# A change to a kernel

A Trainium2 kernel in raw Bass for eight cores. Each change is traced through the code before it is run; then its result is given, and at the end why.

## The inputs

From the reference program:

~~~python
D_MODEL = 1024
BATCH = 8
SEQ = 2048
DEPTH = 2
CHUNK = 64
Q_BLOCK = 128
N_A = DEPTH // 2
N_B = DEPTH - N_A
CONV_W = 3
N_HEADS = 8
QK_NOPE = 128
QK_ROPE = 64
V_HEAD = 128
Q_LORA = 384
KV_LORA = 256
D_FF = 2816
ROPE_THETA = 10000.0
EPS = 1e-6
NEG_INF = -1e30
MAX_POS_OFFSET = 8192
kernel_name = 'yoco_shortconv_mla_convffn'
def setup_inputs(seed: int = 0) -> dict:
    key = jax.random.key(seed)
    ks = jax.random.split(key, 32)
    f32 = jnp.float32
    resid = (2 * DEPTH) ** -0.5
    def w(k, shape, fan_in, extra=1.0):
        return jax.random.normal(k, shape, f32) * (fan_in ** -0.5) * extra
    def gain(k, shape):
        return 1.0 + 0.02 * jax.random.normal(k, shape, f32)
    x = jax.random.normal(ks[0], (BATCH, SEQ, D_MODEL), f32)
    offsets = jax.random.randint(ks[1], (BATCH, 1), 0, MAX_POS_OFFSET, dtype=jnp.int32)
    positions = offsets + jnp.arange(SEQ, dtype=jnp.int32)[None, :]
    return {
        'x': x,
        'positions': positions,
        'attn_norm': gain(ks[2], (DEPTH, D_MODEL)),
        'ffn_norm': gain(ks[3], (DEPTH, D_MODEL)),
        'final_norm': gain(ks[4], (D_MODEL,)),
        'sc_w_in': w(ks[5], (N_A, D_MODEL, 3 * D_MODEL), D_MODEL),
        'sc_conv_w': w(ks[6], (N_A, CONV_W, D_MODEL), CONV_W),
        'sc_w_out': w(ks[7], (N_A, D_MODEL, D_MODEL), D_MODEL, resid),
        'kv_in_norm': gain(ks[8], (D_MODEL,)),
        'w_dkv': w(ks[9], (D_MODEL, KV_LORA), D_MODEL),
        'kv_latent_norm': gain(ks[10], (KV_LORA,)),
        'w_kr': w(ks[11], (D_MODEL, QK_ROPE), D_MODEL),
        'w_uk': w(ks[12], (KV_LORA, N_HEADS * QK_NOPE), KV_LORA),
        'w_uv': w(ks[13], (KV_LORA, N_HEADS * V_HEAD), KV_LORA),
        'w_dq': w(ks[14], (N_B, D_MODEL, Q_LORA), D_MODEL),
        'q_latent_norm': gain(ks[15], (N_B, Q_LORA)),
        'w_uq': w(ks[16], (N_B, Q_LORA, N_HEADS * (QK_NOPE + QK_ROPE)), Q_LORA),
        'w_o': w(ks[17], (N_B, N_HEADS * V_HEAD, D_MODEL), N_HEADS * V_HEAD, resid),
        'ffn_w_up': w(ks[18], (DEPTH, D_MODEL, 2 * D_FF), D_MODEL),
        'ffn_conv_w': w(ks[19], (DEPTH, CONV_W, D_FF), CONV_W),
        'ffn_conv_b': 0.02 * jax.random.normal(ks[20], (DEPTH, D_FF), f32),
        'ffn_w_down': w(ks[21], (DEPTH, D_FF, D_MODEL), D_FF, resid),
    }
~~~

## The kernel

This version passes the check below. Parts that the changes do not touch are left out, as marked.

~~~python
import contextlib
import math
import numpy as np
import concourse.bass as bass
import concourse.mybir as mybir
from concourse.bass_utils import run_bass_kernel_spmd
F32 = mybir.dt.float32
BF16 = mybir.dt.bfloat16
I32 = mybir.dt.int32
ALU = mybir.AluOpType
AF = mybir.ActivationFunctionType
S = 2048
D = 1024
NTT = 4
TT = 512
DFF = 2816
NHC = 22
GRP = 4
NHEAD = 8
EPS = 1e-6
SCALE = 192.0 ** -0.5
TWO_PI = 2.0 * math.pi
C_ATTN = 0
C_FFN = 16
C_FINAL = 32
C_KVIN = 40
C_KVLAT = 48
C_QLAT = 50
C_SCW = 56
C_FCW = 80
C_FCB = 212
C_INVF = 256
C_SIGN = 257
C_BIAS = 258
C_NCOL = 264
SAME_ENG_SYNC = True
class Res:
    __slots__ = ("name", "last_w", "readers")
    def __init__(self, name):
        self.name = name
        self.last_w = None
        self.readers = []
class Op:
    __slots__ = ("eng", "fn", "deps", "dma", "signal", "seq", "waits", "idx")
class Prog:
    ENGS = ("pe", "act", "dve", "pool", "sp")
    def __init__(self):
        self.ops = []
    def add(self, eng, fn, r=(), w=(), dma=None):
        op = Op()
        op.eng = eng
        op.fn = fn
        op.dma = dma
        op.idx = len(self.ops)
        op.signal = False
        op.seq = None
        deps = {}
        for res in r:
            if res.last_w is not None:
                deps[res.last_w] = True
        for res in w:
            if res.last_w is not None:
                deps[res.last_w] = True
            for rd in res.readers:
                deps.setdefault(rd, False)
        deps.pop(op.idx, None)
        op.deps = deps
        for res in r:
            res.readers.append(op.idx)
        for res in w:
            res.last_w = op.idx
            res.readers = []
        self.ops.append(op)
        return op
    def emit(self, nc, block, stack):
# ... lines 76 to 107 left out
        esem = {e: stack.enter_context(nc.semaphore("s_" + e)) for e in self.ENGS}
        dsem = {k: stack.enter_context(nc.semaphore("d_%s" % (k,))) for k in dma_cnt}
        waited = {e: {} for e in self.ENGS}
        per_eng = {e: [] for e in self.ENGS}
        for op, lst in zip(ops, need):
# ... lines 113 to 118 left out
            for key, val in ws.items():
                if waited[op.eng].get(key, 0) >= val:
                    continue
                waited[op.eng][key] = val
                out.append((dsem[key[1]] if key[0] == "d" else esem[key[1]], val))
            op.waits = out
            per_eng[op.eng].append(op)
        def run(eng_name):
            def body(e):
                for op in per_eng[eng_name]:
                    for sem, val in op.waits:
                        e.wait_ge(sem, val)
                    if op.fn is None:
                        continue
                    ins = op.fn(e)
                    if op.dma is not None:
                        ins.then_inc(dsem[op.dma], 16)
                    elif op.signal:
                        ins.then_inc(esem[eng_name], 1)
            return body
        block.tensor(run("pe"))
# ... lines 140 to 144 left out
class Buf:
    BLK = 512
    def __init__(self, nc, stack, name, nbytes):
        self.nbytes = nbytes
        self.h = stack.enter_context(nc.sbuf_tensor("sb_" + name, [128, nbytes // 2], BF16))
        self.b16 = self.h[:, :]
        self.f32 = self.h[:, :].bitcast(F32)
        self.i32 = self.h[:, :].bitcast(I32)
        self.blocks = [Res("%s_%d" % (name, i)) for i in range((nbytes + self.BLK - 1) // self.BLK)]
    def at(self, off, n, dt=BF16, p=(0, 128)):
        sz = 2 if dt == BF16 else 4
        assert off % sz == 0 and off + n * sz <= self.nbytes
        base = self.b16 if dt == BF16 else (self.f32 if dt == F32 else self.i32)
        ap = base[p[0]:p[1], off // sz: off // sz + n]
        return View(ap, self.blocks[off // self.BLK: (off + n * sz + self.BLK - 1) // self.BLK])
class View:
    __slots__ = ("ap", "res")
    def __init__(self, ap, res):
        self.ap = ap
        self.res = res
def flat(items):
    out = []
    for it in items:
        if isinstance(it, (list, tuple)):
            out.extend(flat(it))
        elif isinstance(it, View):
            out.extend(it.res)
        else:
            out.append(it)
    return out
class BankPool:
    def __init__(self, ids):
        self.ids = list(ids)
        self.i = 0
    def next(self):
        b = self.ids[self.i % len(self.ids)]
        self.i += 1
        return b
    def resize(self, n):
        b = self.ids[(self.i - 1) % len(self.ids)] if self.i else -1
        self.ids = list(range(n))
        self.i = (b + 1) % n if b < n else 0
def build(stop_after=None):
    nc = bass.Bass("TRN2", target_bir_lowering=False)
    prog = Prog()
    def add(eng, fn, r=(), w=(), dma=None):
        return prog.add(eng, fn, r=flat(r), w=flat(w), dma=dma)
    def dram(name, shape, dt, kind="ExternalInput"):
        return nc.dram_tensor(name, shape, dt, kind=kind).ap()
    xT_d = dram("xT", [NTT, 128, 8 * TT], F32)
    pos_d = dram("pos", [128, S], I32)
    cst_d = dram("cst", [128, C_NCOL], F32)
    cb_d = dram("cb", [128, 256], F32)
    win_d = dram("w_in", [8, 128, 8 * 3 * 128], F32)
    wout_d = dram("w_out", [8, 128, 8 * 128], F32)
# ... lines 200 to 207 left out
    wo_d = dram("w_o", [8, 128, 8 * 128], F32)
    out_d = dram("outT", [NTT, 128, 8 * TT], F32, kind="ExternalOutput")
    with contextlib.ExitStack() as stack:
        def buf(name, nbytes):
            return Buf(nc, stack, name, nbytes)
        K = 1024
        h = buf("h", 64 * K)
        A = buf("A", 32 * K)
        B = buf("B", 32 * K)
        W1 = buf("W1", 4 * K)
        W2 = buf("W2", 12 * K)
        W3 = buf("W3", 12 * K)
        W4 = buf("W4", 16 * K)
        Dg = buf("Dg", 512 + 8 * K)
        E = buf("E", 19 * K)
        cstb = buf("cst", 4 * C_NCOL)
        cbb = buf("cb", 512)
        sq = buf("sq", 4 * K)
        rsb = buf("rs", 2 * K)
        hal = buf("hal", 64)
        banks = [stack.enter_context(nc.psum_tensor("ps%d" % i, [128, TT], F32)) for i in range(8)]
        PS = [Res("PS%d" % i) for i in range(8)]
        HAL = [Res("HAL%d" % j) for j in range(8)]
        CST = Res("CST")
        CB = Res("CB")
        EPSC = Res("EPSC")
        OUT = [Res("OUT%d" % i) for i in range(16)]
        cst = cstb.f32
        ones = cbb.b16[:, 0:128]
        Jm = cbb.b16[:, 128:256]
        mb = BankPool(range(6))
        nb = BankPool([6, 7])
        def ccol(i):
            return cst[:, i:i + 1]
        ccol_eps = ccol(C_NCOL - 1)
        def H(c, tt, n=1):
            return h.at((tt * 8 + c) * 2 * K, n * TT, F32)
        def As(c, tt):
            return A.at((tt * 8 + c) * K, TT)
        def Bs(r, tt):
            return B.at((r * 4 + tt) * K, TT)
        def wdma(view, in_ap, key, rear=None):
            ap = view.ap if rear is None else rear(view.ap)
            add("pool", lambda e: e.dma_start(out=ap, in_=in_ap, max_dma_last_dim=4096), w=[view], dma=key)
        def sdma(view, in_ap, key, r=()):
            add("sp", lambda e: e.dma_start(out=view.ap, in_=in_ap), r=r, w=[view], dma=key)
        def mm_group(bank, pairs, rres):
            n = len(pairs)
            def fn(e):
                ins = None
                for i, (l, r) in enumerate(pairs):
                    ins = e.matmul(banks[bank][:, :], l, r, start=(i == 0), stop=(i == n - 1))
                return ins
            add("pe", fn, r=rres, w=[PS[bank]])
        sqi = [0]
        class Norm:
            def __init__(self, chunks, src, gcol, dst, nfeat, rs, pool=nb):
                self.pool = pool
                self.n, self.src, self.gcol, self.dst, self.nfeat, self.rs = chunks, src, gcol, dst, nfeat, rs
                self.bank = None
                self.pending = []
            def sq(self, c, n):
                s_ = sqi[0] % 2
                sqi[0] += 1
                v = sq.at(s_ * 2 * K, n * TT)
                s = self.src(c, n)
                add("act", lambda e: e.activation(out=v.ap, in_=s.ap, func=AF.Square), r=[s], w=[v])
                self.pending.append((c, n, v))
            def mm(self):
                if self.bank is None:
                    self.bank = self.pool.next()
                bank = self.bank
                c, n, v = self.pending.pop(0)
                for i in range(n):
                    add("pe", lambda e, i=i: e.matmul(banks[bank][:, :], ones, v.ap[:, i * TT:(i + 1) * TT],
                                                      start=(c + i == 0), stop=(c + i == self.n - 1)),
                        r=[v, CB], w=[PS[bank]])
            def sqmm(self, c, n):
                self.sq(c, n)
                self.mm()
            def fin(self):
                bank, rs = self.bank, self.rs
                add("act", lambda e: e.activation(out=rs.ap, in_=banks[bank][:, :], func=AF.Ln, bias=ccol_eps,
                                                  scale=1.0 / self.nfeat), r=[PS[bank], EPSC], w=[rs])
                add("act", lambda e: e.activation(out=rs.ap, in_=rs.ap, func=AF.Exp, scale=-0.5), r=[rs], w=[rs])
            def scale(self, c):
                s, d, rs = self.src(c, 1), self.dst(c), self.rs
                if self.gcol is None:
                    add("dve", lambda e: e.tensor_tensor(out=d.ap, in0=s.ap, in1=rs.ap, op=ALU.mult),
                        r=[s, rs], w=[d])
                else:
                    add("dve", lambda e: e.scalar_tensor_tensor(
                        out=d.ap, in0=s.ap, scalar=ccol(self.gcol + c), in1=rs.ap, op0=ALU.mult, op1=ALU.mult),
                        r=[s, rs, CST], w=[d])
        rs_h = rsb.at(0, TT, F32)
        def hnorm(tt, gcol, dst):
            return Norm(8, lambda c, n: H(c, tt, n), gcol, lambda c: dst(c, tt), float(D), rs_h)
        add("sp", lambda e: e.dma_start(out=cst[:, :], in_=cst_d[:, :]), w=[CST], dma="cst")
        wdma(View(cbb.b16[:, :], [CB]), cb_d[:, :], "cb")
        for q4 in range(4):
            sdma(H(2 * q4, 0, 2), xT_d[0, :, q4 * 1024:(q4 + 1) * 1024], "x0_%d" % q4)
        add("dve", lambda e: e.memset(ccol_eps, EPS), r=[CST], w=[EPSC])
        def resid(bank, oc, tt):
            hv = H(oc, tt)
            add("dve", lambda e: e.tensor_tensor(out=hv.ap, in0=banks[bank][:, :], in1=hv.ap, op=ALU.add),
                r=[PS[bank], hv], w=[hv])
        def closing(norm, n):
            out = [[] for _ in range(n)]
            def f0():
                norm.mm()
                norm.sq(6, 2)
            def f1():
                norm.mm()
                norm.fin()
            out[0].append(f0)
            out[1].append(f1)
            for c in range(8):
                out[2 + c * (n - 2) // 8].append(lambda c=c: norm.scale(c))
            return out
        def merged(*lists):
            n = max(len(x) for x in lists)
            return [[f for x in lists if i < len(x) for f in x[i]] for i in range(n)]
        def play(fill, i):
            if i < len(fill):
                for f in fill[i]:
                    f()
        def out_tiles(tt, groups, norm, fill=(), sums=(4, 6)):
            for oc in range(8):
                pairs, rr = groups(oc, tt)
                bank = mb.next()
                mm_group(bank, pairs, rr)
                resid(bank, oc, tt)
                play(fill, oc)
                if oc in sums:
                    norm.mm()
                if oc in (3, 5, 7):
                    norm.sq(oc - 3, 2)
        def wout_panel(oc):
            return W4.at(oc * 2 * K, 1024)
        def proj_groups(src):
            def g(oc, tt):
                p = wout_panel(oc)
                wv = p.ap.rearrange("p (k n) -> p k n", k=8)
                return [(wv[:, k, :], src(k, tt).ap) for k in range(8)], [p] + [src(k, tt) for k in range(8)]
            return g
        def mixer0():
            norms = [hnorm(tt, C_ATTN, As) for tt in range(NTT)]
            slots = [W2.at(0, 3072), W2.at(6 * K, 3072), W3.at(0, 3072), W3.at(6 * K, 3072)]
            slot_of = [0, 1, 2, 3, 0, 1, 0, 1]
            def win(j, after=()):
                view = slots[slot_of[j]]
                add("pool", lambda e: e.dma_start(out=view.ap, in_=win_d[j], max_dma_last_dim=4096), r=after,
                    w=[view], dma="win%d" % slot_of[j])
            def xin(tt, after):
                sdma(H(0, tt, 8), xT_d[tt], "x%d" % tt, r=after)
            win(0, [H(0, 0, 2)])
            win(1, [H(4, 0, 2)])
            xin(1, [slots[0]])
            win(2, [slots[1]])
            win(3, [H(0, 1)])
            xin(2, [slots[2]])
            xin(3, [slots[3]])
            wo_view = W4.at(0, 8 * 1024)
            wo3 = wout_d.rearrange("o p n -> p o n")
            add("pool", lambda e: e.dma_start(out=wo_view.ap.rearrange("p (o n) -> p o n", o=8), in_=wo3,
                                              max_dma_last_dim=4096), r=[H(0, NTT - 1)], w=[wo_view], dma="wo0")
            cnt = [0]
            def unit(j, tt, fill=(), paced=False):
                it = cnt[0]
                cnt[0] += 1
                slot = slots[slot_of[j]]
                wv = slot.ap.rearrange("p (k t n) -> p k t n", k=8, t=3)
                bc, bu, bb = mb.next(), mb.next(), mb.next()
                arr = [As(k, tt) for k in range(8)]
                if paced:
                    for k in range(8):
                        for which, bank in ((1, bc), (2, bu), (0, bb)):
                            add("pe", lambda e, k=k, which=which, bank=bank: e.matmul(
                                banks[bank][:, :], wv[:, k, which, :], arr[k].ap, start=(k == 0), stop=(k == 7)),
                                r=[slot, arr[k]], w=[PS[bank]])
                if paced:
                    for f in fill:
                        f()
                for gi, (which, bank) in enumerate(() if paced else ((1, bc), (2, bu), (0, bb))):
                    mm_group(bank, [(wv[:, k, which, :], arr[k].ap) for k in range(8)], [slot] + arr)
                    for f in fill[gi:gi + 1]:
                        f()
                csb = E.at((it % 2) * 2 * K, TT, F32)
                y = E.at((2 + it % 2) * 2 * K, TT, F32)
                m0 = 512 + (it % 3) * 2560
                m = Dg.at(m0, TT, F32)
                mh = Dg.at(m0 - 8, 2, F32)
                ml = Dg.at(m0 + 2040, 2, F32)
                hj = hal.f32[:, 2 * j:2 * j + 2]
                if tt == 0:
                    add("dve", lambda e: e.memset(mh.ap, 0.0), w=[mh])
                else:
                    add("dve", lambda e: e.tensor_copy(out=mh.ap, in_=hj), r=[HAL[j]], w=[mh])
                add("act", lambda e: e.copy(out=csb.ap, in_=banks[bc][:, :]), r=[PS[bc]], w=[csb])
                add("dve", lambda e: e.tensor_tensor(out=m.ap, in0=banks[bu][:, :], in1=csb.ap, op=ALU.mult),
                    r=[PS[bu], csb], w=[m])
                if tt < NTT - 1:
                    add("dve", lambda e: e.tensor_copy(out=hj, in_=ml.ap), r=[ml], w=[HAL[j]])
                def tap(k):
                    return Dg.at(m0 - 8 + 4 * k, TT, F32)
                t0 = tap(0)
                add("dve", lambda e: e.tensor_scalar(out=y.ap, in0=t0.ap, scalar1=ccol(C_SCW + j), scalar2=None,
                                                     op0=ALU.mult), r=[t0, CST], w=[y])
                for k in (1, 2):
                    tk = tap(k)
                    add("dve", lambda e, k=k, tk=tk: e.scalar_tensor_tensor(
                        out=y.ap, in0=tk.ap, scalar=ccol(C_SCW + k * 8 + j), in1=y.ap,
                        op0=ALU.mult, op1=ALU.add), r=[tk, CST, y], w=[y])
                z = Bs(j, tt)
                add("dve", lambda e: e.tensor_tensor(out=z.ap, in0=banks[bb][:, :], in1=y.ap, op=ALU.mult),
                    r=[PS[bb], y], w=[z])
            def squares(n):
                return [lambda c=c: n.sqmm(c, 2) for c in (0, 2, 4, 6)]
            def finish(n):
                n.fin()
                for c in range(8):
                    n.scale(c)
            for f in squares(norms[0]):
                f()
            finish(norms[0])
            no = lambda: None
            def spread(n):
                sc = lambda *cs: (lambda: [n.scale(c) for c in cs])
                q = squares(n)
                return [[q[0], q[1], q[2]], [lambda: (q[3](), n.fin()), no, sc(0, 1, 2, 3)], [no, no, sc(4, 5, 6, 7)], []]
            unit(0, 0, paced=True)
            unit(1, 0)
            for f in squares(norms[1]):
                f()
            finish(norms[1])
            unit(0, 1, paced=True)
            unit(1, 1)
            unit(2, 0)
            unit(2, 1)
            q = squares(norms[2])
            unit(3, 0, [q[0], q[1], q[2]])
            sc2 = lambda *cs: (lambda: [norms[2].scale(c) for c in cs])
            unit(3, 1, [lambda: (q[3](), norms[2].fin()), no, sc2(0, 1, 2, 3)])
            sc2(4, 5, 6, 7)()
            f = spread(norms[3])
            unit(0, 2, f[0], paced=True)
            for j in range(1, 4):
                unit(j, 2, f[j])
            for j in range(4):
                unit(j, 3)
                if j < 2:
                    win(j + 4)
            mb.resize(8)
            for j in range(4, 8):
                for tt in range(NTT):
                    unit(j, tt)
                if j + 2 < 8:
                    win(j + 2)
            mb.resize(6)
            return proj_groups(Bs)
        def ffn(l, opening, closing_):
            groups = [(g0, min(g0 + GRP, NHC)) for g0 in range(0, NHC, GRP)]
            last = len(groups) - 1
            def up_slot(j):
                return W3.at((j % 3) * 4 * K, 2048)
            def dn_slot(gi, n):
                return W4.at((gi % 2) * 8 * K, n * 1024)
            def up_dma(j):
                wdma(up_slot(j), wup_d[l, j], "wup%d" % (j % 3))
            def dn_dma(gi):
                g0, g1 = groups[gi]
                n = g1 - g0
                wdma(dn_slot(gi, n), wdn_d[l, g0:g1].rearrange("j p n -> p j n"), "wdn%d" % (gi % 2),
                     lambda ap: ap.rearrange("p (j n) -> p j n", j=n))
            cnt = [0]
# ... lines 483 to 486 left out
            def drain_silu():
                while slag:
                    slag.pop(0)()
            def drain_lag():
                while lag:
                    lag.pop(0)()
            def up(j, tt, after_first=None, downs=()):
# ... lines 494 to 497 left out
                arr = [As(k, tt) for k in range(8)]
                bg, bv = mb.next(), mb.next()
                mm_group(bg, [(wv[:, k, 0, :], arr[k].ap) for k in range(8)], [slot] + arr)
                if after_first is not None:
                    after_first()
                mm_group(bv, [(wv[:, k, 1, :], arr[k].ap) for k in range(8)], [slot] + arr)
# ... lines 504 to 506 left out
                ab = Bs(((j // GRP) % 2) * 4 + j % GRP, tt)
                add("act", lambda e: e.copy(out=g.ap, in_=banks[bg][:, :]), r=[PS[bg]], w=[g])
                def tap(k):
                    return Dg.at(512 + tt * 2 * K - 8 + 4 * k, TT, F32)
# ... lines 511 to 519 left out
                def silu():
                    add("act", lambda e: e.activation(out=s.ap, in_=y.ap, func=AF.Silu,
                                                      bias=ccol(C_FCB + l * NHC + j)), r=[y, CST], w=[s])
# ... lines 523 to 527 left out
                def gate():
                    add("dve", lambda e: e.tensor_tensor(
                        out=ab.ap, in0=banks[bv][:, :], in1=s.ap, op=ALU.mult), r=[PS[bv], s], w=[ab])
# ... lines 531 to 536 left out
                for _ in range(2):
                    if fillers:
                        fillers.pop(0)()
            def dn_pairs(gis, oc, tt):
                pairs, rr = [], []
                for gi in gis:
                    g0, g1 = groups[gi]
                    slot = dn_slot(gi, g1 - g0)
                    wv = slot.ap.rearrange("p (j n) -> p j n", j=g1 - g0)
                    rr.append(slot)
                    for jj in range(g1 - g0):
                        ab = Bs((gi % 2) * 4 + jj, tt)
                        rr.append(ab)
                        pairs.append((wv[:, jj, oc * 128:(oc + 1) * 128], ab.ap))
                return pairs, rr
            def down(gi, tt, oc):
                pairs, rr = dn_pairs([gi], oc, tt)
                bank = mb.next()
                mm_group(bank, pairs, rr)
                resid(bank, oc, tt)
# ... lines 557 to 588 left out
        def up_prefetch(l):
            for j in range(3):
                wdma(W3.at(j * 4 * K, 2048), wup_d[l, j], "wup%d" % j)
        def opened(norm):
            def f():
                norm.mm()
                norm.sqmm(6, 2)
                norm.fin()
                for c in range(8):
                    norm.scale(c)
            return f
# ... lines 600 to 607 left out
        RTk = B.at(26 * K, TT)
        def wuq_slot(s_):
            return W4.at(4 * K + s_ * 3 * K, 1536)
        def ckv(c, tt):
            return Dg.at((c * 4 + tt) * K, TT)
        def kr(tt):
            return W2.at(8 * K + tt * K, TT)
        def cq(c, tt):
            return W3.at((c * 4 + tt) * K, TT)
        def fold(dst, stage_off, ncol, gcol):
            for k in range(8):
                s = W2.at(stage_off + k * ncol * 4, ncol, F32)
                d = View(dst.ap[:, k * ncol:(k + 1) * ncol], dst.res)
                add("pool", lambda e, s=s, d=d, k=k: e.tensor_scalar(
                    out=d.ap, in0=s.ap, scalar1=ccol(gcol + k), scalar2=None, op0=ALU.mult), r=[s, CST], w=[d])
# ... lines 623 to 634 left out
                def first(pi_=pi_, sl=sl, a=a):
                    sdma(pi_, pos_d[:, sl], "pos")
                    add("dve", lambda e: e.tensor_scalar(out=a.ap, in0=pi_.ap, scalar1=ccol(C_INVF), scalar2=None,
                                                         op0=ALU.mult), r=[pi_, CST], w=[a])
# ... lines 639 to 655 left out
        def ffn0_at(gi, fillers):
            if gi == 0:
                sdma(W2.at(0, 2048, F32), wdkv_d[:, :], "kv0")
                sdma(W2.at(8 * K, 1024, F32), wkr_d[:, :], "kv1")
            elif gi == 1:
                fold(wdkv, 0, 256, C_KVIN)
                fold(wkr, 8 * K, 128, C_KVIN)
                sdma(W2.at(0, 3072, F32), wdq_d[:, :], "kv2")
            elif gi == 2:
                fold(wdq, 0, 384, C_ATTN + 8)
            elif gi == 3:
                fillers.extend(rope_args())
        rope_cnt = [0]
        rs_q = B.at(28 * K, TT, F32)
        rs_k = B.at(30 * K, TT, F32)
        def ffn0_tail(groups):
            def sines():
                for tt in range(NTT):
                    t = T0(tt)
                    add("act", lambda e, t=t: e.activation(out=t.ap, in_=t.ap, func=AF.Sin, bias=ccol(C_BIAS),
                                                           scale=ccol(C_SIGN)), r=[t, CST], w=[t])
# ... lines 677 to 682 left out
            krw = wkr.ap.rearrange("p (k n) -> p k n", k=8)
            def kvq(tt, fill=()):
                arr = [As(k, tt) for k in range(8)]
                base = (E, 0) if tt % 2 == 0 else (B, 16 * K)
                def raw(c, n=1):
                    return base[0].at(base[1] + c * 2 * K, n * TT, F32)
                nq = Norm(3, lambda c, n: raw(2 + c, n), C_QLAT, lambda c: cq(c, tt), 384.0, rs_q, mb)
                nk = Norm(2, raw, C_KVLAT, lambda c: ckv(c, tt), 256.0, rs_k, mb)
                def grp(w, wv, c, dst):
                    bank = mb.next()
                    mm_group(bank, [(wv[:, k, c * 128:(c + 1) * 128], arr[k].ap) for k in range(8)], [w] + arr)
                    add("act", lambda e: e.copy(out=dst.ap, in_=banks[bank][:, :]), r=[PS[bank]], w=[dst])
# ... lines 695 to 710 left out
                def j_sum():
                    b2 = mb.next()
                    add("pe", lambda e: e.matmul(banks[b2][:, :], Jm, tb.ap, start=True, stop=True),
                        r=[tb, CB], w=[PS[b2]])
                    add("dve", lambda e: e.tensor_copy(out=kt.ap[0:64, :], in_=banks[b2][0:64, :]),
                        r=[PS[b2]], w=[kt])
                def first():
                    nq.mm()
                    nk.sq(0, 2)
                    nq.fin()
                def second():
                    nk.mm()
                    nk.fin()
                    j_sum()
# ... lines 725 to 746 left out
            def kr_copy():
                add("sp", lambda e: e.dma_start(out=kr1.ap[hi, :], in_=kr0.ap[lo, :]), r=[kr0], w=[kr1], dma="kr1")
            return lat + [[kr_copy]]
        def mla(lat):
            def pt(i):
                return E.at(i * K, TT)
# ... lines 753 to 765 left out
            QN, KN, VH = 0, 1, 2
            def part(hd, r, lo=0, n=S):
                return B.at(((hd % 2) * 3 + r) * 4 * K + lo * 2, n)
            def qrope(pr, lo=0, n=S):
                return B.at(24 * K + (pr % 2) * 4 * K + lo * 2, n)
            def copy_out(eng, bank, dst):
                if eng == "act":
                    add("act", lambda e: e.copy(out=dst.ap, in_=banks[bank][:, :]), r=[PS[bank]], w=[dst])
                else:
                    add("dve", lambda e: e.tensor_copy(out=dst.ap, in_=banks[bank][:, :]), r=[PS[bank]], w=[dst])
            def wq_of(pr):
                slot = wuq_slot(pr % 2)
                return slot, slot.ap.rearrange("p (k n) -> p k n", k=3)
            def p_qn(hd, tt, pool, eng="dve"):
                slot, wq = wq_of(hd // 2)
                c0 = (hd % 2) * 128
                bank = pool.next()
                mm_group(bank, [(wq[:, k, c0:c0 + 128], cq(k, tt).ap) for k in range(3)],
                         [slot] + [cq(k, tt) for k in range(3)])
                copy_out(eng, bank, part(hd, QN, tt * TT, TT))
            def p_k(hd, tt, pool, eng="dve"):
                bank = pool.next()
                mm_group(bank, [(wukv[:, k, hd * 128:(hd + 1) * 128], ckv(k, tt).ap) for k in range(2)],
                         [wuk] + [ckv(k, tt) for k in range(2)])
                copy_out(eng, bank, part(hd, KN, tt * TT, TT))
            def p_v(hd, tt, pool, eng="dve"):
                bank = pool.next()
                cv = [ckv(k, tt) for k in range(2)]
                def fn(e):
                    ins = None
                    for kb4 in range(4):
                        for k in range(2):
                            ins = e.matmul(banks[bank][:, kb4 * 128:(kb4 + 1) * 128],
                                           cv[k].ap[:, kb4 * 128:(kb4 + 1) * 128],
                                           wuvv[:, k, hd * 128:(hd + 1) * 128], start=(k == 0), stop=(k == 1))
                    return ins
                add("pe", fn, r=[wuv] + cv, w=[PS[bank]])
                copy_out(eng, bank, part(hd, VH, tt * TT, TT))
            def p_rope(pr, tt, which, pool):
                slot, wq = wq_of(pr)
                bank = pool.next()
                c0 = 256 + 128 * which
                mm_group(bank, [(wq[:, k, c0:c0 + 128], cq(k, tt).ap) for k in range(3)],
                         [slot] + [cq(k, tt) for k in range(3)])
                tab = E.at(10 * K + tt * 2 * K, TT, F32) if which == 0 else T0(tt)
                t = (t1, t2)[which]
                add("dve", lambda e: e.tensor_tensor(out=t.ap, in0=banks[bank][:, :], in1=tab.ap, op=ALU.mult),
                    r=[PS[bank], tab], w=[t])
                if which == 1:
                    d = qrope(pr, tt * TT, TT)
                    add("dve", lambda e: e.tensor_tensor(out=d.ap, in0=t1.ap, in1=t2.ap, op=ALU.add),
                        r=[t1, t2], w=[d])
            def head_pieces(hd, tts, pool, eng="dve"):
                out = []
                for tt in tts:
                    for f in (p_k, p_qn, p_v):
                        out.append(lambda f=f, tt=tt: f(hd, tt, pool, eng if f is not p_v else "dve"))
                return out
            def rope_pieces(pr, tts, pool):
                return [lambda tt=tt, w_=w_: p_rope(pr, tt, w_, pool) for tt in tts for w_ in (0, 1)]
            def wuq_next(pr):
                return lambda: wdma(wuq_slot(pr % 2), wuq_d[pr], "wa%d" % (2 + pr % 2))
            def emit_S(hd, qt, kb):
                q0 = qt * TT
                d = kb - 4 * qt
                c0 = 128 * d if d > 0 else 0
                sbk = sb_.next()
                Kh = part(hd, KN, kb * 128, 128)
                kx = (kr0, kr1)[hd % 2]
                kx = View(kx.ap[:, kb * 128:(kb + 1) * 128], kx.res[kb // 2:kb // 2 + 1])
                qn, qr = part(hd, QN, q0 + c0, TT - c0), qrope(hd // 2, q0 + c0, TT - c0)
                def fn(e):
                    e.matmul(banks[sbk][:, c0:TT], Kh.ap, qn.ap, start=True, stop=False)
                    return e.matmul(banks[sbk][:, c0:TT], kx.ap, qr.ap, start=False, stop=True)
                add("pe", fn, r=[Kh, kx, qn, qr], w=[PS[sbk]])
                return sbk
            cur = {}
            todo = []
            def emit_rest(hd, qt, kb, sbk):
                nkb = 4 * qt + 4
                d = kb - 4 * qt
                c0 = 128 * d if d > 0 else 0
                if kb == 0:
                    cur["ob"], cur["lb"] = ob_.next(), lb_.next()
                ob, lb = cur["ob"], cur["lb"]
                if d < 0:
                    p = pt(pt_cnt[0] % 3)
                    pt_cnt[0] += 1
                    add("act", lambda e: e.activation(out=p.ap, in_=banks[sbk][:, :], func=AF.Exp, scale=SCALE),
                        r=[PS[sbk]], w=[p])
                else:
                    p = pt(3 + d)
                    add("act", lambda e: e.activation(out=p.ap[:, c0 + 64:TT], in_=banks[sbk][:, c0 + 64:TT],
                                                      func=AF.Exp, scale=SCALE), r=[PS[sbk]], w=[p])
                    add("act", lambda e: e.activation(out=p.ap[0:64, c0:c0 + 64], in_=banks[sbk][0:64, c0:c0 + 64],
                                                      func=AF.Exp, scale=SCALE), r=[PS[sbk]], w=[p])
                first, last = (kb == 0), (kb == nkb - 1)
                Vh = part(hd, VH, kb * 128, 128)
                add("pe", lambda e: e.matmul(banks[ob][:, c0:TT], Vh.ap, p.ap[:, c0:TT], start=first, stop=last),
                    r=[Vh, p], w=[PS[ob]])
                add("pe", lambda e: e.matmul(banks[lb][:, c0:TT], ones, p.ap[:, c0:TT], start=first, stop=last),
                    r=[CB, p], w=[PS[lb]])
                if last:
                    dst = As(hd, qt)
                    def ln():
                        add("act", lambda e: e.activation(out=rs2.ap, in_=banks[lb][:, :], func=AF.Ln),
                            r=[PS[lb]], w=[rs2])
                    def inv():
                        add("act", lambda e: e.activation(out=rs2.ap, in_=rs2.ap, func=AF.Exp, scale=-1.0),
                            r=[rs2], w=[rs2])
                        add("dve", lambda e: e.tensor_tensor(out=dst.ap, in0=banks[ob][:, :], in1=rs2.ap,
                                                             op=ALU.mult), r=[PS[ob], rs2], w=[dst])
                    todo.extend([None, ln, None, inv])
            t01 = head_pieces(0, (0, 1), mb, "act")
            head = (t01[:5] + rope_pieces(0, (0,), mb) + t01[5:] + rope_pieces(0, (1,), mb)
                    + head_pieces(0, (2,), mb, "act"))
            for i, p in enumerate(head):
                p()
                play(lat, i)
            steps = [(hd, qt, kb) for hd in range(NHEAD) for qt in range(NTT) for kb in range(4 * qt + 4)]
            LOOK = 2
            early, late = head_pieces(0, (3,), mb_) + rope_pieces(0, (2, 3), mb_), []
            sq_ = []
            for j in range(LOOK):
                sq_.append(emit_S(*steps[j]))
            for i, (hd, qt, kb) in enumerate(steps):
                k = i % 40
                if k == 0:
                    nxt = hd + 1
                    late = head_pieces(nxt, range(NTT), mb_) if nxt < NHEAD else []
                    if nxt % 2 == 0 and nxt < NHEAD:
                        late += rope_pieces(nxt // 2, (0, 1), mb_)
                    elif nxt // 2 + 2 < NHEAD // 2:
                        late.append(wuq_next(nxt // 2 + 2))
                    n_early, n_late = len(early), len(late)
                    if hd == NHEAD - 1:
                        for oc in range(8):
                            wdma(wout_panel(oc), wo_d[oc], "wo%d" % oc)
                        up_prefetch(1)
                sbk = sq_.pop(0)
                if i + LOOK < len(steps):
                    sq_.append(emit_S(*steps[i + LOOK]))
                if k < 10:
                    while n_early and n_early - len(early) < (k + 1) * n_early / 9 and early:
                        early.pop(0)()
                    if not n_early and n_late - len(late) < (k + 1) * n_late / 37 and late:
                        late.pop(0)()
                else:
                    lim = (k + 1) * n_late / 37 if not n_early else (k - 9) * n_late / 28
                    while n_late - len(late) < lim and late:
                        late.pop(0)()
                if k == 39:
                    nxt = hd + 1
                    early = rope_pieces(nxt // 2, (2, 3), mb_) if nxt % 2 == 0 and nxt < NHEAD else []
                emit_rest(hd, qt, kb, sbk)
                if todo:
                    f = todo.pop(0)
                    if f is not None:
                        f()
            for t_ in todo:
                if t_ is not None:
                    t_()
            return proj_groups(As)
        def ffn1_tail(groups):
            norms = [hnorm(tt, C_FINAL, H) for tt in range(NTT)]
            def store(tt):
                add("sp", lambda e: e.dma_start(out=out_d[tt], in_=H(0, tt, 8).ap), r=[H(0, tt, 8)], w=[OUT[tt]],
                    dma="o%d" % tt)
            for tt in range(NTT):
                out_tiles(tt, groups, norms[tt], closing(norms[tt - 1], 8) if tt else ())
                if tt > 0:
                    store(tt - 1)
            norms[3].mm()
            norms[3].sqmm(6, 2)
            norms[3].fin()
            for c in range(8):
                norms[3].scale(c)
                if c % 2 == 1:
                    v = H(c - 1, 3, 2)
                    add("sp", lambda e, c=c, v=v: e.dma_start(out=out_d[3, :, (c - 1) * TT:(c + 1) * TT], in_=v.ap),
                        r=[v], w=[OUT[4 + c]], dma="o3_%d" % c)
            add("sp", None, r=OUT, w=[])
        def proj_stage(groups, gcol):
            norms = [hnorm(tt, gcol, As) for tt in range(NTT)]
            for tt in range(NTT):
                out_tiles(tt, groups, norms[tt], closing(norms[tt - 1], 8) if tt else ())
            return opened(norms[3])
        g = mixer0()
        up_prefetch(0)
        op = proj_stage(g, C_FFN)
        lat = ffn(0, op, {"at": ffn0_at, "tail": ffn0_tail})
        g = mla(lat)
        op = proj_stage(g, C_FFN + 8)
        ffn(1, op, {"tail": ffn1_tail})
        with nc.Block() as block:
            prog.emit(nc, block, stack)
    nc._prog_stats = prog.stats
    return nc
def _kchunk(w):
    K, N = w.shape
    return np.ascontiguousarray(w.reshape(K // 128, 128, N).transpose(1, 0, 2))
def _prep_shared(inp):
# ... lines 968 to 970 left out
    def put(col, vec):
        n = vec.shape[0] // 128
        cst[:, col:col + n] = vec.reshape(n, 128).T
    for l in range(2):
        put(C_ATTN + l * 8, inp["attn_norm"][l])
        put(C_FFN + l * 8, inp["ffn_norm"][l])
    put(C_FINAL, inp["final_norm"])
    put(C_KVIN, inp["kv_in_norm"])
    put(C_KVLAT, inp["kv_latent_norm"])
# ... lines 980 to 984 left out
    for l in range(2):
        put(C_FCB + l * NHC, inp["ffn_conv_b"][l])
    half = 32
    inv_freq = (1.0 / (np.float32(10000.0) ** (np.arange(half, dtype=f) / np.float32(half)))).astype(f)
    cst[:, C_INVF] = inv_freq[np.arange(128) % 32]
    sign = np.ones(128, f)
    sign[64:96] = -1.0
    cst[:, C_SIGN] = sign
    cst[0:64, C_BIAS] = np.float32(math.pi / 2)
    sh["cst"] = cst
    cb = np.zeros((128, 256), f)
    cb[:, 0:128] = 1.0
    pp = np.arange(128)
    cb[:, 128:256] = (pp[:, None] % 64 == pp[None, :] % 64).astype(f)
    sh["cb"] = cb
    w_in = _kchunk(inp["sc_w_in"][0])
    w_in = w_in.reshape(128, 8, 3, 8, 128).transpose(3, 0, 1, 2, 4)
    sh["w_in"] = np.ascontiguousarray(w_in).reshape(8, 128, 8 * 3 * 128)
    def panels(w):
        t = _kchunk(w).reshape(128, 8, 8, 128).transpose(2, 0, 1, 3)
        return np.ascontiguousarray(t).reshape(8, 128, 8 * 128)
# ... lines 1006 to 1024 left out
def _prep_core(inp, b):
    x = inp["x"][b]
    xT = np.ascontiguousarray(x.T.reshape(8, 128, NTT, TT).transpose(2, 1, 0, 3)).reshape(NTT, 128, 8 * TT)
    pos = np.ascontiguousarray(np.broadcast_to(inp["positions"][b].astype(np.int32)[None, :], (128, S)))
    return {"xT": xT, "pos": pos}
_NC_CACHE = []
def run(inputs, trace=False):
    inp = {k: np.asarray(v) for k, v in inputs.items()}
    if not _NC_CACHE:
        _NC_CACHE.append(build())
    nc = _NC_CACHE[0]
    sh = _prep_shared(inp)
    in_maps = []
    for b in range(8):
        m = dict(sh)
        m.update(_prep_core(inp, b))
        in_maps.append(m)
    res = run_bass_kernel_spmd(nc, in_maps, core_ids=list(range(8)), trace=trace)
    outs = []
    for b in range(8):
        oT = np.asarray(res.results[b]["outT"]).reshape(NTT, 128, 8, TT)
        outs.append(oT.transpose(0, 3, 2, 1).reshape(S, D))
    return np.stack(outs).astype(np.float32), res
def kernel(**inputs):
    out, _ = run(inputs)
    return out
~~~

## The check

Each version is built for the chip and then run in the instruction-level simulator with its race detector on. The run must end, and the outputs must be finite and agree with the reference within bounds. A version can fail by a data race, a semaphore race, a deadlock, NaN or inf, wrong values, a read of memory that it has not written, or a refusal by the build. The simulator fills memory that was never written with NaN and refuses most reads of bytes that still belong to an earlier tile.

## Change 1, to the kernel above

~~~diff
--- before.py
+++ after.py
@@ -230,6 +230,7 @@
         HAL = [Res("HAL%d" % j) for j in range(8)]
         CST = Res("CST")
         CB = Res("CB")
+        ONE = Res("ONE")
         EPSC = Res("EPSC")
         OUT = [Res("OUT%d" % i) for i in range(16)]
         cst = cstb.f32
@@ -261,7 +262,8 @@
             add("pe", fn, r=rres, w=[PS[bank]])
         sqi = [0]
         class Norm:
-            def __init__(self, chunks, src, gcol, dst, nfeat, rs, pool=nb):
+            def __init__(self, chunks, src, gcol, dst, nfeat, rs, pool=nb, wid=TT):
+                self.wid = wid
                 self.pool = pool
                 self.n, self.src, self.gcol, self.dst, self.nfeat, self.rs = chunks, src, gcol, dst, nfeat, rs
                 self.bank = None
@@ -269,49 +271,53 @@
             def sq(self, c, n):
                 s_ = sqi[0] % 2
                 sqi[0] += 1
-                v = sq.at(s_ * 2 * K, n * TT)
+                W = self.wid
+                v = sq.at(s_ * 2 * K, n * W)
+                vo = v.ap if W == TT else v.ap.rearrange("p (n w) -> p n w", n=n)
                 s = self.src(c, n)
-                add("act", lambda e: e.activation(out=v.ap, in_=s.ap, func=AF.Square), r=[s], w=[v])
+                add("act", lambda e: e.activation(out=vo, in_=s.ap, func=AF.Square), r=[s], w=[v])
                 self.pending.append((c, n, v))
             def mm(self):
                 if self.bank is None:
                     self.bank = self.pool.next()
                 bank = self.bank
                 c, n, v = self.pending.pop(0)
+                W = self.wid
                 for i in range(n):
-                    add("pe", lambda e, i=i: e.matmul(banks[bank][:, :], ones, v.ap[:, i * TT:(i + 1) * TT],
+                    add("pe", lambda e, i=i: e.matmul(banks[bank][:, 0:W], ones, v.ap[:, i * W:(i + 1) * W],
                                                       start=(c + i == 0), stop=(c + i == self.n - 1)),
-                        r=[v, CB], w=[PS[bank]])
+                        r=[v, ONE], w=[PS[bank]])
             def sqmm(self, c, n):
                 self.sq(c, n)
                 self.mm()
             def fin(self):
-                bank, rs = self.bank, self.rs
-                add("act", lambda e: e.activation(out=rs.ap, in_=banks[bank][:, :], func=AF.Ln, bias=ccol_eps,
+                bank, rs, W = self.bank, self.rs, self.wid
+                add("act", lambda e: e.activation(out=rs.ap, in_=banks[bank][:, 0:W], func=AF.Ln, bias=ccol_eps,
                                                   scale=1.0 / self.nfeat), r=[PS[bank], EPSC], w=[rs])
                 add("act", lambda e: e.activation(out=rs.ap, in_=rs.ap, func=AF.Exp, scale=-0.5), r=[rs], w=[rs])
-            def scale(self, c):
+            def scale(self, c, eng="dve"):
                 s, d, rs = self.src(c, 1), self.dst(c), self.rs
                 if self.gcol is None:
                     add("dve", lambda e: e.tensor_tensor(out=d.ap, in0=s.ap, in1=rs.ap, op=ALU.mult),
                         r=[s, rs], w=[d])
                 else:
-                    add("dve", lambda e: e.scalar_tensor_tensor(
+                    add(eng, lambda e: e.scalar_tensor_tensor(
                         out=d.ap, in0=s.ap, scalar=ccol(self.gcol + c), in1=rs.ap, op0=ALU.mult, op1=ALU.mult),
                         r=[s, rs, CST], w=[d])
         rs_h = rsb.at(0, TT, F32)
         def hnorm(tt, gcol, dst):
             return Norm(8, lambda c, n: H(c, tt, n), gcol, lambda c: dst(c, tt), float(D), rs_h)
         add("sp", lambda e: e.dma_start(out=cst[:, :], in_=cst_d[:, :]), w=[CST], dma="cst")
-        wdma(View(cbb.b16[:, :], [CB]), cb_d[:, :], "cb")
-        for q4 in range(4):
-            sdma(H(2 * q4, 0, 2), xT_d[0, :, q4 * 1024:(q4 + 1) * 1024], "x0_%d" % q4)
+        add("dve", lambda e: e.memset(ones, 1.0), w=[ONE])
+        wdma(View(Jm, [CB]), cb_d[:, 128:256], "cb")
+        for q2 in range(2):
+            sdma(H(4 * q2, 0, 4), xT_d[0, :, q2 * 2048:(q2 + 1) * 2048], "x0_%d" % q2)
         add("dve", lambda e: e.memset(ccol_eps, EPS), r=[CST], w=[EPSC])
         def resid(bank, oc, tt):
             hv = H(oc, tt)
             add("dve", lambda e: e.tensor_tensor(out=hv.ap, in0=banks[bank][:, :], in1=hv.ap, op=ALU.add),
                 r=[PS[bank], hv], w=[hv])
-        def closing(norm, n):
+        def closing(norm, n, pool_c=()):
             out = [[] for _ in range(n)]
             def f0():
                 norm.mm()
@@ -321,8 +327,11 @@
                 norm.fin()
             out[0].append(f0)
             out[1].append(f1)
-            for c in range(8):
-                out[2 + c * (n - 2) // 8].append(lambda c=c: norm.scale(c))
+            cs = [c for c in range(8) if c not in pool_c]
+            for c in pool_c:
+                out[2].append(lambda c=c: norm.scale(c, "pool"))
+            for i, c in enumerate(cs):
+                out[2 + i * (n - 2) // len(cs)].append(lambda c=c: norm.scale(c))
             return out
         def merged(*lists):
             n = max(len(x) for x in lists)
@@ -362,9 +371,10 @@
                 sdma(H(0, tt, 8), xT_d[tt], "x%d" % tt, r=after)
             win(0, [H(0, 0, 2)])
             win(1, [H(4, 0, 2)])
-            xin(1, [slots[0]])
+            for q2 in range(2):
+                sdma(H(4 * q2, 1, 4), xT_d[1, :, q2 * 2048:(q2 + 1) * 2048], "x1_%d" % q2, r=[slots[0]])
             win(2, [slots[1]])
-            win(3, [H(0, 1)])
+            win(3, [H(4, 1)])
             xin(2, [slots[2]])
             xin(3, [slots[3]])
             wo_view = W4.at(0, 8 * 1024)
@@ -436,10 +446,8 @@
                 q = squares(n)
                 return [[q[0], q[1], q[2]], [lambda: (q[3](), n.fin()), no, sc(0, 1, 2, 3)], [no, no, sc(4, 5, 6, 7)], []]
             unit(0, 0, paced=True)
-            unit(1, 0)
-            for f in squares(norms[1]):
-                f()
-            finish(norms[1])
+            q = squares(norms[1])
+            unit(1, 0, [no, lambda: (q[0](), q[1]()), lambda: (q[2](), q[3](), finish(norms[1]))])
             unit(0, 1, paced=True)
             unit(1, 1)
             unit(2, 0)
@@ -864,7 +872,7 @@
                 add("pe", lambda e: e.matmul(banks[ob][:, c0:TT], Vh.ap, p.ap[:, c0:TT], start=first, stop=last),
                     r=[Vh, p], w=[PS[ob]])
                 add("pe", lambda e: e.matmul(banks[lb][:, c0:TT], ones, p.ap[:, c0:TT], start=first, stop=last),
-                    r=[CB, p], w=[PS[lb]])
+                    r=[ONE, p], w=[PS[lb]])
                 if last:
                     dst = As(hd, qt)
                     def ln():
@@ -927,23 +935,78 @@
                     t_()
             return proj_groups(As)
         def ffn1_tail(groups):
-            norms = [hnorm(tt, C_FINAL, H) for tt in range(NTT)]
+            norms = [hnorm(tt, C_FINAL, H) for tt in range(NTT - 1)]
+            HW = TT // 2
             def store(tt):
                 add("sp", lambda e: e.dma_start(out=out_d[tt], in_=H(0, tt, 8).ap), r=[H(0, tt, 8)], w=[OUT[tt]],
                     dma="o%d" % tt)
-            for tt in range(NTT):
-                out_tiles(tt, groups, norms[tt], closing(norms[tt - 1], 8) if tt else ())
+            def Hh(c, half, n=1):
+                v = H(c, 3, n)
+                ap = v.ap.rearrange("p (n w) -> p n w", n=n)[:, :, half * HW:(half + 1) * HW]
+                per = len(v.res) // (2 * n)
+                res = [v.res[(2 * i + half) * per + k] for i in range(n) for k in range(per)]
+                if n == 1:
+                    ap = v.ap[:, half * HW:(half + 1) * HW]
+                return View(ap, res)
+            def half_norm(half):
+                return Norm(8, lambda c, n: Hh(c, half, n), C_FINAL, lambda c: Hh(c, half), float(D),
+                            rsb.at(half * 2 * HW * 2, HW, F32), wid=HW)
+            pool_c = (6, 7)
+            def scales(norm, cs):
+                for c in cs:
+                    norm.scale(c, "pool" if c in pool_c else "dve")
+            def half_tile(half, norm, fill):
+                for oc in range(8):
+                    pairs, rr = groups(oc, 3)
+                    pairs = [(a, b[:, half * HW:(half + 1) * HW]) for a, b in pairs]
+                    bank = mb.next()
+                    n = len(pairs)
+                    def fn(e, pairs=pairs, bank=bank, n=n):
+                        ins = None
+                        for i, (a, b) in enumerate(pairs):
+                            ins = e.matmul(banks[bank][:, 0:HW], a, b, start=(i == 0), stop=(i == n - 1))
+                        return ins
+                    add("pe", fn, r=rr, w=[PS[bank]])
+                    hv = Hh(oc, half)
+                    add("dve", lambda e, bank=bank, hv=hv: e.tensor_tensor(
+                        out=hv.ap, in0=banks[bank][:, 0:HW], in1=hv.ap, op=ALU.add), r=[PS[bank], hv], w=[hv])
+                    play(fill, oc)
+                    if oc in (4, 6):
+                        norm.mm()
+                    if oc in (3, 5, 6, 7):
+                        c0 = {3: 0, 5: 2, 6: 4, 7: 6}[oc]
+                        norm.sq(c0, 2)
+                        if oc == 7:
+                            norm.mm()
+            for tt in range(NTT - 1):
+                out_tiles(tt, groups, norms[tt], closing(norms[tt - 1], 8, pool_c) if tt else ())
                 if tt > 0:
                     store(tt - 1)
-            norms[3].mm()
-            norms[3].sqmm(6, 2)
-            norms[3].fin()
-            for c in range(8):
-                norms[3].scale(c)
-                if c % 2 == 1:
-                    v = H(c - 1, 3, 2)
-                    add("sp", lambda e, c=c, v=v: e.dma_start(out=out_d[3, :, (c - 1) * TT:(c + 1) * TT], in_=v.ap),
-                        r=[v], w=[OUT[4 + c]], dma="o3_%d" % c)
+            na, nb2 = half_norm(0), half_norm(1)
+            fill = closing(norms[2], 8, pool_c)
+            half_tile(0, na, fill)
+            store(2)
+            def a_end():
+                na.mm()
+                na.fin()
+            half_tile(1, nb2, [[], [a_end], [], [lambda: scales(na, (6, 0))], [lambda: scales(na, (7, 1))],
+                               [lambda: scales(na, (2,))], [lambda: scales(na, (3,))], []])
+            scales(na, (4, 5))
+            o3 = out_d[3].rearrange("p (c n) -> p c n", c=8)
+            def store_half(half, c, n, key, eng):
+                v = Hh(c, half, n)
+                add(eng, lambda e: e.dma_start(out=o3[:, c:c + n, half * HW:(half + 1) * HW], in_=v.ap),
+                    r=[v], w=[OUT[4 + key]], dma="o3_%d" % key)
+            nb2.mm()
+            nb2.fin()
+            store_half(0, 0, 8, 0, "sp")
+            scales(nb2, (6, 0, 7, 1))
+            store_half(1, 0, 2, 1, "sp")
+            scales(nb2, (2, 3))
+            store_half(1, 2, 2, 2, "sp")
+            scales(nb2, (4, 5))
+            store_half(1, 4, 2, 3, "sp")
+            store_half(1, 6, 2, 4, "sp")
             add("sp", None, r=OUT, w=[])
         def proj_stage(groups, gcol):
             norms = [hnorm(tt, gcol, As) for tt in range(NTT)]
~~~

### Trace

1. The diff, hunk by hunk.
- New `ONE = Res("ONE")`.
- `Norm` gains `wid`. `sq`, `mm` and `fin` use W columns, and `mm` reads `ONE` instead of `CB`. `scale` gains `eng`.
- Setup: `ones` is memset by DVE, the "cb" DMA writes only `Jm`, and x tile 0 arrives in two DMAs instead of four.
- `closing` gains `pool_c`.
- `mixer0`: x tile 1 arrives in two DMAs, `win(3)` waits on `H(4, 1)`, and the squares and scales of `norms[1]` move into `unit(1, 0)`.
- `mla`: the row-sum matmul reads `ONE`.
- `ffn1_tail`: tile 3 is split into two 256-column halves, some scales move to Pool, and stores use keys `o3_0` to `o3_4`.

2. Constants. `ones = cbb.b16[:, 0:128]` is bytes 0 to 255, and `Jm` is bytes 256 to 511. Does anything still need `CB` for the ones? The memset has `w=[ONE]`, and both printed readers, `Norm.mm` and the `lb` matmul, name `ONE`. The DMA is `View(Jm, [CB])` from `cb_d[:, 128:256]`, 128 columns on each side. It casts fp32 to bf16 on Pool, which the Trainium skill's DMA page gives to GpSimd. The two writers touch disjoint bytes. The value is 1.0, as in `cb[:, 0:128] = 1.0`. `j_sum` reads `Jm` with `CB`. A left-out reader of `ones` cannot be checked, but any on PE follows the first norm matmul, which already waited for `ONE`.

3. x loads. `H(4*q2, 0, 4)` is 4*512 = 2048 columns. For q2=0 it is x columns 0..2047 into chunks 0..3, and for q2=1 it is 2048..4095 into chunks 4..7. All eight chunks are covered. `win(0, [H(0, 0, 2)])` finds `x0_0` as last writer, and `win(1, [H(4, 0, 2)])` finds `x0_1`. Both tile-1 DMAs read `slots[0]`, written by `win(0)`. `win(3, [H(4, 1)])` waits for `x1_1`. The chain is x0_0, win0, x1_1, win3, and every dependency points to an earlier op, so SP and Pool cannot form a cycle. Each `x0_*` and `x1_*` key is used once, so no two DMAs share a count. The old `x1` key is gone, because `xin` now serves only 2 and 3.

4. `unit(1, 0, [...])`. This call is not paced, so `fill[gi:gi+1]` runs one entry after each group.
- gi=0 runs `no`, which is defined above this call.
- gi=1 runs `q[0]`, `q[1]`.
- gi=2 runs `q[2]`, `q[3]`, `finish(norms[1])`.

Are the lambdas bound to the wrong `q`? They run inside this call, before `q = squares(norms[2])`. The accumulation uses bank 7 from `nb`, while the unit's three banks come from `mb` 0..5, so the interleaved groups do not share a bank. The scales write `As(c, 1)` before `unit(0, 1)` reads it. The DVE may wait for tile 1 before it consumes the unit's PSUM. That wait needs only x1 and PE squares issued before it, so no circle forms.

5. `Norm` at W=256. `sq.at(s_*2K, 512)` is 1024 bytes in a 2 KiB slot. `vo` is [128, 2, 256], matching `Hh(c, half, 2)`. The matmul reads `v.ap[:, i*256:(i+1)*256]` and writes `banks[bank][:, 0:256]`. `fin` reads those same columns, so no unwritten column is read. At W=512 all slices reduce to the old ones.

6. `Hh`. `H(c, 3, 1)` is 2048 bytes, four 512-byte blocks.
- n=1: per=2, so half 0 gets blocks 0,1 and half 1 gets 2,3.
- n=2: 8 blocks, per=2, so half 1 gets 2,3,6,7.
- n=8: 32 blocks, per=2, last i=7, half 1: (15)*2 = 30,31.

A half is 256*4 = 1024 bytes, exactly two blocks. Names and bytes agree. The access patterns keep partitions in dim 0.

7. Is `rs` shared wrongly? `half*2*HW*2` is 0 or 1024, each 1024 bytes inside the 2 KiB `rsb`. `norms[2]` uses all four blocks. Its last scale is added at oc=7 of `half_tile(0)`, before `na.fin` at oc=1 of `half_tile(1)`, so `na.fin` gets write-after-read edges to DVE and Pool readers. `nb2.fin` writes the other two blocks.

8. Pending queue of `na`.
- oc3: sq(0).
- oc4: mm pops 0.
- oc5: sq(2).
- oc6: mm pops 2, then sq(4).
- oc7: sq(6), then mm pops 4.

Is a square slot overwritten before its matmul? The slots alternate: 0 in a, 2 in b, 4 in a, 6 in b. Slot a's reader was added at oc4 and slot b's at oc6, both before the rewrite. `a_end` pops 6, whose i=1 gives c+i=7 and stop. `start` is on c+i=0 only. `nb2` follows the same course and its last `nb2.mm()` pops 6. Before them, `norms[2]` leaves 4 pending, and `f0` and `f1` pop 4 and 6. The squares read chunks up to 1, 3, 5 and 7, all already updated by their `oc`.

9. Banks in the tail. `nb` alternates 6, 7, 6 for norms 0..2, then 7 for `na` and 6 for `nb2`. `nb2`'s first matmul at oc=4 writes PS6, whose earlier reader, `norms[2].fin`, precedes it. `na.fin` at oc=1 reads bank 7. The down groups use `mb`; its size inside the left-out part of `ffn` is unseen, though `mixer0` ends with `mb.resize(6)`. Each down matmul overwrites columns 0..255 from `start`, and DVE reads only those.

10. Down operands. `groups(oc, 3)` gives moving operands `ab.ap` of [128, 512] from the printed `dn_pairs`, cut to `half*256:(half+1)*256`. The resources stay whole, which only adds edges. Lambdas in the loop bind `pairs`, `bank`, `n` and `hv` by default arguments.

11. Scales on Pool. `closing` puts 6 and 7 at out[2], and the other six at `2 + i*6//6` = 2..7. With empty `pool_c` the formula is the old one. The Pool op reads H, `rs` and a cst column, all SBUF, and writes SBUF, so the PSUM ban is not met. Each core handles its own 16 partitions on both sides. Is `scalar_tensor_tensor` accepted on Pool? `fold` runs `tensor_scalar` with a pointer scalar there, a related form only. The Trainium skill does not say whether this two-tensor form is accepted, so a risk of refusal remains.

12. Coverage of scales and stores. `na` scales 6,0,7,1,2,3 in fills and 4,5 after: all eight, before `store_half(0, 0, 8, 0)`. `nb2` scales 6,0,7,1, then 2,3, then 4,5. Its stores cover 0-1, 2-3, 4-5, 6-7, each after its scales. `store(2)` follows oc=7, where chunk 5 is scaled. `o3` is [128, 8, 512], and the slices match [128, n, 256]. `OUT` indices 4..8 are under 16, and the closing `r=OUT` waits on all. Half-0 stores overlap half-1 scales in time but name disjoint bytes, as step 6 shows.

13. Weighing. No wrong value, missing edge or cycle was found. The riskiest new access is the strided half-0 store beside DVE and Pool writes to half 1, closed by `res = [v.res[(2 * i + half) * per + k] ...]`. What remains is the build's acceptance of the Pool `scalar_tensor_tensor`, plus the unseen lines. The forecast is a pass.

Verdict before the run: it passes the check (chance of passing: 80 in 100).

### Result

The version was refused by the build.

~~~text
ValueError: I-15332: Engine Pool is invalid for TensorScalarPtr instruction. Must be DVE. A scalar_tensor_tensor runs only on the Vector engine (DVE), and the compiler refuses the program. Use nc.vector.scalar_tensor_tensor
  line 1024, in build: prog.emit(nc, block, stack)
  line 142, in emit: block.gpsimd(run("pool"))
  line 133, in body: ins = op.fn(e)
  line 304, in <lambda>: add(eng, lambda e: e.scalar_tensor_tensor(
~~~

## Trying a fix

The build refuses one instruction: at line 304, `add(eng, lambda e: e.scalar_tensor_tensor(` in `Norm.scale`, reached from `run("pool")` (line 142) through `op.fn(e)` (line 133). The message says that this form runs only on DVE. The change set it off by replacing the fixed `"dve"` with `eng`. Chunks 6 and 7 then receive `"pool"` from `closing(..., pool_c)` and from `scales`, with `gcol` equal to `C_FINAL`, so the fused branch is taken. Step 11 left this open. A repair has to supply the same product in Pool instructions: gain times source, then times `rs`. Sending the chunks back to DVE would drop the aim. Both callers pass through `scale`, so splitting the operation there mends every printed Pool use.

~~~diff
--- before.py
+++ after.py
@@ -301,6 +301,12 @@
                     add("dve", lambda e: e.tensor_tensor(out=d.ap, in0=s.ap, in1=rs.ap, op=ALU.mult),
                         r=[s, rs], w=[d])
+                elif eng == "pool":
+                    add("pool", lambda e: e.tensor_scalar(
+                        out=d.ap, in0=s.ap, scalar1=ccol(self.gcol + c), scalar2=None, op0=ALU.mult),
+                        r=[s, CST], w=[d])
+                    add("pool", lambda e: e.tensor_tensor(out=d.ap, in0=d.ap, in1=rs.ap, op=ALU.mult),
+                        r=[d, rs], w=[d])
                 else:
-                    add(eng, lambda e: e.scalar_tensor_tensor(
+                    add("dve", lambda e: e.scalar_tensor_tensor(
                         out=d.ap, in0=s.ap, scalar=ccol(self.gcol + c), in1=rs.ap, op0=ALU.mult, op1=ALU.mult),
                         r=[s, rs, CST], w=[d])
~~~

`fold` already builds `tensor_scalar` with a pointer scalar on Pool, and the Trainium skill's GPSIMD page describes `tensor_tensor` there. The multiplication order stays as in the fused form. New is a Pool read-after-write on `d`; its resources give it a true dependency, likely waited for under `SAME_ENG_SYNC`. All operands are in SBUF, and the partitions match. A hidden fault in the half-width tail is the main risk, but a pass is likelier. Chance of passing: 84 in 100.

The patched version passed the check.

The pass confirms that the build accepts `tensor_scalar` and `tensor_tensor` on Pool and that the split keeps the values within bounds; the patched version was not run on a chip. The patch cures the fault for the check. Chunks 6 and 7 stay on Pool, at the price of two Pool instructions per scale and a dependency through `d`. Whether that dependency becomes a semaphore wait is decided in left-out lines of `emit`, so the printed code does not show the wait. The printed code shows no other Pool use to mend.

## Why change 1 failed

The deciding rule comes from the build's own message: a `scalar_tensor_tensor` is accepted on the Vector engine and nowhere else. Before the change `Norm.scale` issued it with the literal `"dve"`, so no caller could send it to another engine. The `gcol is None` branch still has that protection.

On a chip. The build refuses this version, so no program exists and nothing reaches a chip.

The trace in hindsight. Step 11 stood at the right place and asked the right question, "Is `scalar_tensor_tensor` accepted on Pool?". It then leaned on `fold`, which runs `tensor_scalar` on Pool, called that "a related form only", and left the refusal as a risk. Step 13 forecast a pass, at 80 in 100, on that open point.

A `tensor_scalar` has one tensor input. The new instruction has two, `in0=s.ap` and `in1=rs.ap`, beside a pointer scalar, so `fold` was no evidence for it. It was evidence for the first half of the patched version, which multiplies by the gain with a `tensor_scalar` and by `rs` with a `tensor_tensor`.

The printed kernel gave a hint, though no proof: its printed `scalar_tensor_tensor` calls, in `scale` and in the taps of `unit`, were issued with `add("dve", ...)`, and the change was the first printed place to put one on Pool.

Step 4 has a slip in "PE squares": `Norm.sq` issues the squares with `add("act", ...)`, and the sums in `Norm.mm` run on PE. Its finding of no cycle does not depend on that.

To carry over. When a change moves an existing instruction to another engine, check that the exact instruction form is accepted there; a `tensor_scalar` on Pool does not show that `scalar_tensor_tensor` is, and the builder here allows the latter on DVE only.
